# Transformer layer: four gated branches, squared-ReLU feed-forward, final RMS norm

A Trainium2 kernel in Tile, and a series of changes to it. Each change is traced through the code, then its result is given.

The kernel streams packed weight units from DRAM through `next_unit` and `right_unit`, splits each into a high and a low float32r part on the scalar engine and on the vector or Pool engine, and forms every main product with three matmuls in `mm3`. The outputs of the four branches are gated, summed into `merged`, projected, and added to the residual. The second feed-forward product runs as the seven block products of `PRODS`, whose results are added into the residual tiles `xt`. After the last addition to a block its squares are summed into `ssq`; `row_out` then makes the row factor `y`, multiplies by the gain `gf`, and stores the row. Tracked tile dependencies, limited slots per tag, and the edges made by `behind` order the engines.

## The inputs

The reference program's inputs, by name, type and shape:

~~~text
x: float32 [1, 512, 1024]
norm1_g: float32 [1, 1024]
w_in: float32 [1, 1024, 3284]
w_gate: float32 [1, 1024, 4096]
b_gate: float32 [1, 4096]
kv_norm_g: float32 [1, 128]
w_uk: float32 [1, 4, 64, 128]
w_uv: float32 [1, 4, 128, 64]
rel_bias: float32 [32, 4]
w_gk2: float32 [1, 16, 256]
b_gk: float32 [1, 256]
gla_norm_g: float32 [1, 64]
conv_w: float32 [1, 4, 256]
conv_b: float32 [1, 256]
w_rg_a: float32 [1, 4, 64, 64]
b_rg_a: float32 [1, 256]
w_rg_x: float32 [1, 4, 64, 64]
b_rg_x: float32 [1, 256]
lru_lambda: float32 [1, 256]
lb_param: float32 [1, 256]
hgrn_norm_g: float32 [1, 64]
w_br_a: float32 [1, 256, 1024]
w_br_b: float32 [1, 256, 1024]
w_br_c: float32 [1, 256, 1024]
w_br_d: float32 [1, 256, 1024]
w_out: float32 [1, 1024, 1024]
norm2_g: float32 [1, 1024]
w_ff1: float32 [1, 1024, 4096]
w_ff2: float32 [1, 4096, 1024]
final_norm_g: float32 [1024]
~~~

## The kernel

This version passes the check below. Parts that the changes do not touch are left out, as marked.

~~~python
import math
from contextlib import ExitStack, contextmanager
import numpy as np
import concourse.bass as bass
import concourse.tile as tile
from concourse import mybir
F32 = mybir.dt.float32
FR = mybir.dt.float32r
U8 = mybir.dt.uint8
AF = mybir.ActivationFunctionType
OP = mybir.AluOpType
AX = mybir.AxisListType
T = 512
D = 1024
KT = D // 128
DFF = 4 * D
NH = 4
EPS = 1e-6
NEG = -1e30
SENT = -3e38
TOPK = min(256, T // 4)
LB_FLOOR = 1e-20
LN_SHIFT = 40
LEVELS = (32, 16, 8, 4, 2, 1)
TCARGS = {"schedule_with_timeline_sim": True}
NPM_BANKS, NA_BANKS, NG_BANKS = 3, 3, 2
AHEAD = 6
LAG = 3
PIECES = 2
LO0, LO1 = 5, 24
P0 = 4
WARM, WARMN = 10, 128
NZ, NY, NG = 13, 8, 2
PLACE = {"rg0": 212, "kup0": 421, "lg00": 440, "pT00": 521, "lg01": 569, "lg20": 827, "bkt0": 1126}
BANDS = {"dma": 0, "ev": 100000, "split": 200000, "norm": 250000, "C": 300000, "A": 400000, "D": 500000, "B": 600000, "left": 800000,
         "mm": 900000}
IN_SPLITS = (256, 128, 256, 64, 4, 256, 256, 256, 16, 256, 256, 256, 256, 256, 256, 256)
IN_NAMES = ("a_q", "a_ckv", "a_iq", "a_ik", "a_iw", "b_q", "b_k", "b_v", "b_lr", "b_r",
            "c_x", "c_y", "d_q", "d_f", "d_i", "d_g")
IN_OFF = dict(zip(IN_NAMES, np.concatenate([[0], np.cumsum(IN_SPLITS)[:-1]]).tolist()))
FF1 = [j * 16 + 2 * g + kk for g in range(8) for kk in range(2) for j in range(2)]
PRODS = (
    ((1, 0), (1, 1), "11", ((1, 0, 1), (1, 1, -1))),
    ((0, 0), (0, 1), "22", ((0, 0, 1), (0, 1, -1))),
    ((1, 0), (0, 0), "11+12", ((1, 1, 1),)),
    ((0, 0), None, "12+22", ((0, 1, 1), (1, 1, 1))),
    ((1, 1), None, "21+11", ((1, 0, 1), (0, 0, 1))),
    ((0, 0), (1, 1), "11-22", ((1, 1, 1), (0, 0, 1))),
    ((0, 1), (1, 1), "21+22", ((0, 0, 1),)),
)
GATES = (2, 0, 3, 1)
def gate_units(n):
    return [("gate", n, m) for m in range(KT)]
# ... lines 54 to 67 left out
def unit_width(u):
    return 1280 if u[0] == "gate" else 1024
UNITS = unit_list()
UNIT_OF = {u: n for n, u in enumerate(UNITS)}
UNIT_AT = np.concatenate([[0], np.cumsum([128 * unit_width(u) for u in UNITS])]).tolist()
PV = {}
# ... lines 74 to 78 left out
NPV = _n
PM = {"wuk": 0, "wuv": 256, "rga": 512, "rgx": 768, "gk2": 1024}
NPM = 1280
NB = 383
NCN = 384
def t5_bucket_of(n):
    n = np.maximum(np.asarray(n, np.int64), 0)
    nf = np.maximum(n, 16).astype(np.float32)
    large = 16 + (np.log(nf / np.float32(16)) / np.float32(math.log(128 / 16)) * np.float32(16)).astype(np.int32)
    large = np.minimum(large, 31)
    return np.where(n < 16, n, large)
def constants():
    c = np.zeros((128, NCN), np.float32)
    i = np.arange(128)
    c[:, 0:128] = np.eye(128)
    c[:, 128:256] = (i[:, None] // 64 == i[None, :] // 64)
    c[:, 256:384] = np.where(i[None, :] <= i[:, None], 0.0, NEG)
    c2 = np.zeros((33, NB), np.float32)
    d = 255 - np.arange(NB)
    b = t5_bucket_of(d)
    for e in range(NB):
        if d[e] >= 0:
            c2[b[e], e] = 1.0
        else:
            c2[32, e] = NEG
    m = np.zeros((128, len(LEVELS) * 128), np.float32)
    for n, s in enumerate(LEVELS):
        jj, ii = i[:, None], i[None, :]
        cross = (jj // (2 * s) == ii // (2 * s)) & (jj % (2 * s) < s) & (ii % (2 * s) >= s)
        m[:, n * 128:(n + 1) * 128] = cross | ((jj == ii) & (jj % (2 * s) == s))
    return c, c2, m
def body(tc, xT, wts, pv_in, pm_in, relb, cn_in, cn2_in, mk_in, gf_in, outT, dbg=None):
    nc = tc.nc
    V, S, P, G, SY = nc.vector, nc.scalar, nc.tensor, nc.gpsimd, nc.sync
# ... lines 113 to 115 left out
    def band(name):
        old = tc.cur_priority
        tc.cur_priority = bands[name]
        yield
        bands[name] = tc.cur_priority
        tc.cur_priority = old
    cst = es.enter_context(tc.tile_pool(name="cst", bufs=1))
    raws = es.enter_context(tc.tile_pool(name="raws", bufs=2))
    whl = es.enter_context(tc.tile_pool(name="whl", bufs=2 * PIECES))
    psm = es.enter_context(tc.tile_pool(name="psm", bufs=NPM_BANKS, space=bass.MemoryType.PSUM))
    psb = es.enter_context(tc.tile_pool(name="psb", bufs=1, space=bass.MemoryType.PSUM))
    dr = es.enter_context(tc.tile_pool(name="dr", bufs=1, space=bass.MemoryType.DRAM))
    def bank(name):
        return psb.tile([128, T], F32, tag="g", bufs=NG_BANKS, name=name)
    def abank(name):
        return psb.tile([128, T], F32, tag="a", bufs=NA_BANKS, name=name)
    def mbank(name):
        return psm.tile([128, T], F32, tag="m", name=name)
    def dump(name, ap):
        if dbg and name in dbg:
            if ap.dtype == FR:
                ap = ap.bitcast(F32)
            SY.dma_start(dbg[name], ap)
    stream = {"n": 0}
    lo_pick = {"n": 0}
    def next_unit(kind, nblk, parts=1, cuts=1):
        n = stream["n"]
        assert UNITS[n] == kind, (UNITS[n], kind)
        stream["n"] += 1
        w = unit_width(kind)
        src = wts[UNIT_AT[n]:UNIT_AT[n + 1]].rearrange("(p w) -> p w", p=128)
        raw = raws.tile([128, 1280], F32, tag="raw", name=f"raw{n}")
        for i in range(parts):
            c = slice(i * w // parts, (i + 1) * w // parts)
            with band("dma"):
                SY.dma_start(raw[:, c], src[:, c])
        return split(n, raw, w, nblk, cuts)
    def split(n, raw, w, nblk, cuts=1):
        his, los = [], []
        wp = w // PIECES
        bw = w // nblk
        for i in range(PIECES):
            hi = whl.tile([128, 1280 // PIECES], FR, tag="hi", name=f"hi{n}_{i}")
            lo = whl.tile([128, 1280 // PIECES], FR, tag="lo", name=f"lo{n}_{i}")
            for j in range(cuts):
                c = slice(j * wp // cuts, (j + 1) * wp // cuts)
                rc = slice(i * wp + c.start, i * wp + c.stop)
                with band("split"):
                    stream["copy"] = S.copy(hi[:, c], raw[:, rc])
                    eng = G if LO_ENG(n) else V
                    stream["lo"] = eng.tensor_sub(lo[:, c], raw[:, rc], hi[:, c].bitcast(F32))
            for j in range(nblk // PIECES):
                c = slice(j * bw, (j + 1) * bw)
                his.append(hi[:, c])
                los.append(lo[:, c])
        return his, los
    def LO_ENG(n):
        return LO0 <= n < LO1
    main, groups = [], {}
    def mm3(out, lh, ll, rh, rl, start, stop):
        mms = [P.matmul(out, lh, rh, start=start, stop=False),
               P.matmul(out, lh, rl, start=False, stop=False),
               P.matmul(out, ll, rh, start=False, stop=stop)]
        main.extend(mms)
        return mms
    class Branch:
        @staticmethod
        def matmul(group, *a, **k):
            i = P.matmul(*a, **k)
            groups.setdefault(group, []).append(i)
            return i
        @staticmethod
        def transpose(group, *a, **k):
            i = P.transpose(*a, **k)
            groups.setdefault(group, []).append(i)
            return i
    B = Branch
    persist = es.enter_context(tc.tile_pool(name="hn", bufs=1))
    zp = es.enter_context(tc.tile_pool(name="zp", bufs=1))
    early = ExitStack()
    ep = early.enter_context(tc.tile_pool(name="ep", bufs=1))
    def mk_alloc(pool, tag, bufs):
        def alloc(name, dt=F32):
            return pool.tile([128, T], dt, tag=tag, bufs=bufs, name=name)
        return alloc
    zt = mk_alloc(zp, "z", NZ)
    et = mk_alloc(ep, "e", 8)
    with band("dma"):
        pv = cst.tile([128, NPV], F32, name="pv")
        SY.dma_start(pv, pv_in)
    def load_constants():
        cn = cst.tile([128, NCN], F32, name="cn")
        SY.dma_start(cn, cn_in)
        pm = cst.tile([128, NPM], F32, name="pm")
        SY.dma_start(pm, pm_in)
        rb = cst.tile([33, 4], F32, name="rb")
        SY.dma_start(rb, relb)
        b31 = cst.tile([128, 4], F32, name="b31")
        SY.dma_start(b31, bass.AP(tensor=relb.tensor, offset=relb.offset + 31 * 4, ap=[[0, 128], [1, 4]]))
        mk = cst.tile([128, len(LEVELS) * 128], U8, name="mk")
        nmk = len(LEVELS) * 64
        for j in range(2):
            mf = ep.tile([128, T], F32, name=f"mf{j}")
# ... lines 219 to 221 left out
    def pvc(name, j=0):
        c = PV[name] + j
        return pv[:, c:c + 1]
    with band("split"):
        ones = cst.tile([128, 128], F32, name="ones")
        G.memset(ones, 1.0)
        seg = cst.tile([128, T], F32, tag="seg", bufs=1, name="seg")
# ... lines 229 to 232 left out
    with band("split"):
        ones_r = cst.tile([128, 128], FR, name="ones_r")
        V.tensor_copy(ones_r, ones)
        eps = cst.tile([128, 1], F32, name="eps")
        G.memset(eps, EPS)
        lead = cst.tile([128, 32], F32, name="lead")
        G.memset(lead, 0.0)
        G.memset(lead[:, 0:1], 1.0)
        sel = cst.tile([128, 2, 128], FR, name="sel")
# ... lines 242 to 248 left out
        for n in "bd":
            lone[n] = cst.tile([128, 2, 2, 4], F32, name=f"lone{n}")
            G.memset(lone[n], 0.0)
    def behind(later, earlier):
        for i in later:
            for e in earlier:
                tc.add_manual_dep(i.ins, e.ins.name, mybir.DependencyInfo(mybir.DependencyClass.NoSync,
                                                                          mybir.DependencyReason.DATA), reason="order")
    def in_line(mms):
        for a, b in zip(mms, mms[1:]):
            behind([b], [a])
    def sums(ps, w, x, alloc, eng, group="sums"):
        h, l = alloc("smh", FR), alloc("sml", FR)
        S.copy(h, x)
        eng.tensor_sub(l, x, h.bitcast(F32))
        if ps is not None:
            B.matmul(group, ps, w, h, start=True, stop=False)
            B.matmul(group, ps, w, l, start=False, stop=True)
        return h, l
    rs_acts = []
    def rsqrt_newton(name, ps, scale, alloc, before=(), after=()):
        v, t, y = (alloc(name + n)[:, 0:ps.shape[-1]] for n in "vly")
        i1 = S.activation(t, ps, AF.Ln, scale=scale, bias=eps)
        V.tensor_scalar(v, ps, scale, EPS, op0=OP.mult, op1=OP.add)
        i2 = S.activation(y, t, AF.Exp, scale=-0.5)
        behind([i1], after)
        behind(before, [i1, i2])
        rs_acts[:] = [i1, i2]
        V.tensor_mul(t, v, y)
        V.scalar_tensor_tensor(t, t, -0.5, y, op0=OP.mult, op1=OP.mult)
        V.scalar_tensor_tensor(y, t, 1.5, y, op0=OP.add, op1=OP.mult)
        return y
    xs, xh, xl = [], [], []
    def load_x(k):
        x = ep.tile([128, T], F32, name=f"x{k}")
        hl2 = persist.tile([128, 2, T], FR, tag=f"p{k}", name=f"xh{k}")
        h, l = hl2[:, 0], hl2[:, 1]
        with band("dma"):
            SY.dma_start(x, xT[k])
        with band("split"):
            S.activation(h, x, AF.Copy, scale=pvc("g1", k))
            V.scalar_tensor_tensor(l, x, pvc("g1", k), h.bitcast(F32), op0=OP.mult, op1=OP.subtract)
        xs.append(x)
        xh.append(h)
        xl.append(l)
    Z = {}
    def std_tile(kind, name, xh, xl):
        hi, lo = next_unit(kind, unit_width(kind) // 128)
        with band("mm"):
            ps = mbank(f"m_{name}")
            for k in range(KT):
                mm3(ps, hi[k], lo[k], xh[k], xl[k], k == 0, k == KT - 1)
        return (ps, hi, lo) if kind[0] == "gate" else ps
# ... lines 302 to 320 left out
    bones = cst.tile([128, 128], FR, name="bones")
# ... lines 322 to 324 left out
    with band("norm"):
# ... lines 326 to 338 left out
        n1 = lambda name: zp.tile([128, T], F32, tag="rstd", bufs=1, name=name) if name == "n1y" else et(name)
        rstd = rsqrt_newton("n1", ps, 1.0 / D, n1)
        rst = cst.tile([128, 4], F32, name="rst")
        V.tensor_copy(rst, rsqrt_newton("n2", ps2[:, 0:4], 1.0 / D, et))
        dump("rstd", rstd)
    def evict_first(name, ps, in_band="ev"):
        with band(in_band):
            z = zt("z_" + name)
            V.tensor_mul(z, ps, rstd)
            Z[name] = z
            dump("z_" + name, z)
# ... lines 350 to 366 left out
    ap_ = es.enter_context(tc.tile_pool(name="ap", bufs=1, reuse_waits="tile"))
    gp = es.enter_context(tc.tile_pool(name="gp", bufs=1, reuse_waits="tile"))
    yp = es.enter_context(tc.tile_pool(name="yp", bufs=1, reuse_waits="tile"))
    A_TAGS = {"sc": 2, "sn": 2, "L": 4, "pT": 4, "rel": 4, "kup0": 1, "kup1": 1, "vup0": 1, "vup1": 1}
    G_TAGS = {"b": 1, "eb": 1, "qe": 1, "dl": 1, "ktm": 1, "at0": 1, "at1": 1, "k": 1, "g": 1, "q": 1, "w": 5}
    def slots(pool, tags):
        return [(pool, t, n) for t, n in tags.items() for _ in range(n)]
    def at_(tag):
        return mk_alloc(ap_, tag, A_TAGS[tag])
    def yt(name, dt=F32):
        return yp.tile([128, T], dt, tag="y", bufs=NY, name=name)
    def gt_(tag, name, dt=F32):
        tag = {"wl": "w", "dd": "w", "nw": "w", "th": "w"}.get(tag, tag)
        return gp.tile([128, T], dt, tag=tag, bufs=G_TAGS[tag], name=name)
    B_ROLES = {"b": "kup0", "eb": "kup1", "qe": "vup0", "dl": "vup1", "ktm": "sc", "at0": "sc", "at1": "sn", "g": "sn",
               "wl": "rel", "dd": "L", "nw": "L", "th": "pT"}
    def bt_(role, name, dt=F32):
        return at_(B_ROLES[role])(name, dt)
    def in_tile(n, j, scale=1.0):
        ps = std_tile(("in", n, j), f"{n}{j}", xh, xl)
        with band("ev"):
            z = zt(f"z_{n}{j}")
            V.scalar_tensor_tensor(z, ps, scale, rstd, op0=OP.mult, op1=OP.mult)
            Z[f"{n}{j}"] = z
            dump(f"z_{n}{j}", z)
    SH = {}
    ix = {}
    with band("norm"):
        for n in ("iq0", "iq1", "ik"):
            h, l = zt(f"{n}h", FR), yp.tile([128, T], FR, tag="mg", bufs=KT, name=f"{n}l")
# ... lines 397 to 399 left out
    def branch_a():
        with band("A"):
# ... lines 402 to 407 left out
            rvd = dr.tile([4, NB], F32, name="rvd")
            SY.dma_start(rvd, rv)
            rvw = dr.tile([128, 4 * NB], F32, name="rvw")
            a = rvd[:, :]
            SY.dma_start(rvw, bass.AP(tensor=a.tensor, offset=a.offset, ap=[[0, 128], [1, 4 * NB]]))
            toep = cst.tile([128, NH, 256], F32, tag="toep", bufs=1, name="toep")
# ... lines 414 to 417 left out
            iwt = cst.tile([128, 16], F32, name="iwt")
# ... lines 419 to 448 left out
            def select(qt, sc):
                nk = (qt + 1) * 128
                for rnd in range(TOPK // 8):
                    m8 = cst.tile([128, 8], F32, tag="m8", bufs=2, name=f"m8_{qt}_{rnd}")
                    V.max(m8, sc[:, :nk])
                    V.match_replace(sc[:, :nk], m8, sc[:, :nk], SENT)
                sn = at_("sn")(f"sn{qt}")
                V.tensor_scalar(sn[:, :nk], sc[:, :nk], SENT, NEG, op0=OP.not_equal, op1=OP.mult)
                selneg[qt] = sn
# ... lines 458 to 484 left out
            def attend(qt):
                nk = (qt + 1) * 128
                for j in range(2):
# ... lines 488 to 495 left out
                    for i, lg in enumerate(lgs):
                        h = 2 * j + i
                        L = at_("L")(f"L{qt}{h}")
                        nm = cst.tile([128, 1], F32, tag="nm", bufs=4, name=f"nm{qt}{h}")
# ... lines 500 to 509 left out
                        sm = cst.tile([128, 1], F32, tag="sm", bufs=4, name=f"sm{qt}{h}")
# ... lines 511 to 547 left out
    def split_y(name, y):
        h = yt(name + "h", FR)
        l = yt(name + "l", FR)
        S.copy(h, y)
        V.tensor_sub(l, y, h.bitcast(F32))
        return h, l
    def branch_c():
        with band("C"):
            c = lambda n: cst.tile([128, 2], F32, name="c_" + n)
# ... lines 557 to 574 left out
            TAGS = [dict(xc="b", ta="eb", tx="qe", a="at0", a2="at1", th="dl", hs="ktm", y2="w"),
                    dict(xc="k", ta="g", tx="q", a="w", a2="w", th="w", hs="w", y2="w")]
            ct = lambda n, j: gt_(TAGS[j][n], f"{n}{j}")
            XC, TA, TX, E = [], [], [], []
# ... lines 579 to 645 left out
    def gla(pre, gt_, bank, F, q, k, g, sc, vtok, gn, r, out_h, out_l):
# ... lines 647 to 668 left out
        st = cst.tile([128, 192], F32, tag=f"{pre}st{F if pre == 'b' else 0}", bufs=1, name=f"{pre}S{F}")
# ... lines 670 to 776 left out
        def finish(more=()):
            th = gt_("th", f"{pre}th{F}")
            behind([S.activation(th, r, AF.Tanh)], acts + list(more))
            V.scalar_tensor_tensor(th, th, 1.0, r, op0=OP.add, op1=OP.mult)
            G.tensor_mul(ob, ob, th)
            dump(f"y{pre}{F}", ob)
            h, l = split_y(f"{pre}y{F}", ob)
            out_h.append(h)
            out_l.append(l)
        return finish, i_ln
    def branch_d():
        with band("D"):
            c = lambda n: cst.tile([128, 2], F32, name="d_" + n)
# ... lines 790 to 806 left out
            for F in range(2):
# ... lines 808 to 820 left out
                acts.append(S.activation(d1, d1, AF.Exp, scale=-1.0))
                acts.append(S.activation(d1, d1, AF.Ln, bias=1.0))
                V.tensor_scalar(y0, y0, c2[:, F:F + 1], c1[:, F:F + 1], op0=OP.add, op1=OP.max)
                G.tensor_add(y0, y0, d1)
                dump(f"logf{F}", y0)
                acts.append(S.activation(l1, l1, AF.Exp, scale=-1.0))
                V.scalar_tensor_tensor(t, z, 0.0, t, op0=OP.is_le, op1=OP.max)
                G.tensor_mul(t, t, l1)
                G.tensor_scalar(t, t, one[:, F:F + 1], dk[:, F:F + 1], op0=OP.mult, op1=OP.add)
                dump(f"dk{F}", t)
                zq = Z[f"d_q{F}"]
                th = gt_("q", f"dth{F}")
                i_silu = S.activation(th, zq, AF.Tanh)
                if F == 0:
                    behind(acts[1:], acts[:1])
                    behind([i_silu], acts[1:])
                else:
                    behind(acts, [i_ln])
                    behind([i_silu], acts)
                    fin(acts)
                V.scalar_tensor_tensor(th, th, 1.0, zq, op0=OP.add, op1=OP.mult)
                fin, i_ln = gla("d", gt_, bank, F, th, t, y0, 1.0, vtok(1), pvc("hgrng"), Z[f"d_g{F}"], yh, yl)
            fin()
            SH[3] = (yh, yl)
    def branch_b():
        with band("B"):
            yh, yl = [], []
            for F in range(2):
# ... lines 849 to 851 left out
                z, t = alloc("g", f"bz{F}"), alloc("th", f"bt{F}")
                V.tensor_scalar(z, ps, pvc("bgk", F), None, op0=OP.add)
                S.activation(t, z, AF.Abs)
                acts = [S.activation(t, t, AF.Exp, scale=-1.0), S.activation(t, t, AF.Ln, bias=1.0)]
                V.scalar_tensor_tensor(z, z, 0.0, t, op0=OP.min, op1=OP.subtract)
                dump(f"logal{F}", z)
                fin, i_ln = gla("b", alloc, bk, F, Z[f"b_q{F}"], Z[f"b_k{F}"], z, 1.0 / 16.0, vtok(0), pvc("glag"),
                    Z[f"b_r{F}"], yh, yl)
                fin()
            SH[1] = (yh, yl)
    hbg = cst.tile([128, 32], F32, name="hbg")
    V.tensor_scalar_mul(hbg, pv[:, PV["bgate"]:PV["bgate"] + 32], 0.5)
    right = {how: dr.tile([512, 2048], F32, name=f"right{n}") for n, (_, _, how, _) in enumerate(PRODS) if len(how) > 2}
    def whole(ij):
        n = UNIT_OF["ff2", int(ij[0]) - 1, int(ij[1]) - 1, 0]
        return wts[UNIT_AT[n]:UNIT_AT[n] + 512 * 2048].rearrange("(p w) -> p w", p=512)
    pieces = [(how, slice(c * 128, (c + 1) * 128)) for _, _, how, _ in PRODS if "+" in how for c in range(4)]
    def begin_sum(n, after):
        how, rows = pieces[n]
        with band("ev"):
            behind([S.dma_start(right[how][rows], whole(how[:2])[rows])], after)
    def add_sum(n, after):
        how, rows = pieces[n]
        with band("ev"):
            behind([G.dma_start(right[how][rows], whole(how[3:])[rows], accum_op=OP.add, max_dma_last_dim=4096)], after)
    merged = [yp.tile([128, T], F32, tag="mg", bufs=KT, name=f"mg{m}") for m in range(KT)]
    i_gate = []
    def gates(n, is_first, last):
        mh, ml = [], []
        for m in range(KT):
            ps, hi, lo = std_tile(("gate", n, m), f"gt{n}{m}", xh, xl)
            with band("ev"):
                gt = yp.tile([128, T], F32, tag="gt", bufs=NG, name=f"gt{n}{m}")
                step = GATES.index(n) * KT + m
                if 2 <= step < 2 + len(pieces):
                    begin_sum(step - 2, i_gate or [stream["copy"]])
                V.tensor_mul(gt, ps, rstd)
                i_gate[:] = [S.activation(gt, gt, AF.Tanh, scale=0.5, bias=hbg[:, n * 8 + m:n * 8 + m + 1])]
            yh, yl = SH[n]
            with band("mm"):
                ps = mbank(f"m_br{n}{m}")
                for k in range(2):
                    mm3(ps, hi[KT + k], lo[KT + k], yh[k], yl[k], k == 0, k == 1)
            with band("ev"):
                if is_first:
                    V.scalar_tensor_tensor(merged[m], gt, 1.0, ps, op0=OP.add, op1=OP.mult)
                else:
                    V.scalar_tensor_tensor(gt, gt, 1.0, ps, op0=OP.add, op1=OP.mult)
                    i_add = G.tensor_add(merged[m], merged[m], gt)
                    if step >= 16 and step % 2 == 0:
                        add_sum((step - 16) // 2, [i_add])
                if last is not None:
                    dump(f"mg{m}", merged[m])
                    h, l = last(f"mgh{m}", FR), last(f"mgl{m}", FR)
                    S.activation(h, merged[m], AF.Copy, scale=0.5)
                    V.scalar_tensor_tensor(l, merged[m], 0.5, h.bitcast(F32), op0=OP.mult, op1=OP.subtract)
                    mh.append(h)
# ... lines 909 to 914 left out
    for n in ("d_f", "d_q"):
        for j in range(2):
            in_tile(n, j, 1.0 if n == "d_f" else 0.5)
    vt = {}
    for n in range(2):
        for j in range(2):
            hi, lo = next_unit(("in_v", n, j), 4)
            with band("mm"):
                if j == 0:
                    pss = [mbank(f"m_v{n}{c}") for c in range(2)]
                for kk in range(4):
                    k = 4 * j + kk
                    for c in range(4):
                        cc = slice(c * 128, (c + 1) * 128)
                        mms = mm3(pss[c // 2][:, c % 2 * 256:(c % 2 + 1) * 256], xh[k][:, cc], xl[k][:, cc], hi[kk], lo[kk],
                                  k == 0 and c % 2 == 0, k == KT - 1 and c % 2 == 1)
                        if k == 0 and c % 2 == 0:
                            i_clear = mms[0]
                        elif k == 0:
                            behind(mms, [i_clear])
        with band("ev"):
            for c in range(2):
                v = zt(f"vt{n}{c}")
                for i in range(2):
                    S.activation(v[:, i * 256:(i + 1) * 256], pss[c][:, i * 256:(i + 1) * 256], AF.Copy,
                                 scale=rst[:, 2 * c + i:2 * c + i + 1])
                vt[n, c] = v
                dump(f"vt{n}{c}", v)
    def vtok(n):
        return [vt[n, c // 2][:, c % 2 * 256:(c % 2 + 1) * 256] for c in range(4)]
    for j in range(2):
        in_tile("d_g", j, 0.5)
    branch_d()
    gates(2, True, None)
    for n, s in (("b_q", 0.125), ("b_k", 1.0), ("b_r", 0.5)):
        for j in range(2):
            in_tile(n, j, s)
    branch_b()
    gates(0, False, None)
    gates(3, False, None)
    a_slots = slots(ap_, A_TAGS)
    def place(lst):
        it = iter(lst)
        def alloc(name, dt=F32):
            pool, tag, n = next(it)
            return pool.tile([128, T], dt, tag=tag, bufs=n, name=name)
        return alloc
# ... lines 962 to 964 left out
    yy = lambda name, dt=F32: yp.tile([128, T], dt, tag="y", bufs=NY, name=name)
    x2, fh, fl = [], [], []
    acc = x2a("acc2")
    for m in range(KT):
        hi, lo = next_unit(("out", m), KT)
        with band("dma"):
            xr = yp.tile([128, T], F32, tag="gt", bufs=NG, name=f"xr{m}")
# ... lines 972 to 976 left out
        with band("ev"):
# ... lines 978 to 981 left out
            f2 = persist.tile([128, 2, T], FR, tag=f"p{m}", name=f"fh{m}")
            h, l = f2[:, 0], f2[:, 1]
            S.activation(h, x2[m], AF.Copy, scale=pvc("g2", m))
            V.scalar_tensor_tensor(l, x2[m], pvc("g2", m), h.bitcast(F32), op0=OP.mult, op1=OP.subtract)
            fh.append(h)
            fl.append(l)
            if m == 0:
                S.activation(acc, x2[m], AF.Square)
            else:
                sq = yy(f"s2{m}")
                S.activation(sq, x2[m], AF.Square)
                i_acc = G.tensor_add(acc, acc, sq)
                if m % 2:
                    add_sum(8 + m // 2, [i_acc])
    xt, r2 = {}, {}
    def turn():
        for t in range(4):
            for j in range(2):
                with band("mm"):
                    ps = bank(f"xt{t}{j}")
                    for c in range(4):
                        P.transpose(ps[:, c * 128:(c + 1) * 128], x2[4 * j + c][:, t * 128:(t + 1) * 128], ident)
                with band("ev"):
                    xt[t, j] = yp.tile([128, T], F32, tag="mg", bufs=KT, name=f"xt{t}{j}")
                    S.copy(xt[t, j], ps)
        with band("mm"):
            ps = bank("ms2")
            for t in range(4):
                P.matmul(ps[:, t:t + 1], acc[:, t * 128:(t + 1) * 128], ones[:, 0:1], start=True, stop=True)
        with band("ev"):
            r = cst.tile([128, 8], F32, name="r2")
            V.tensor_scalar(r[:, 4:8], ps[:, 0:4], 1.0 / D, EPS, op0=OP.mult, op1=OP.add)
            V.reciprocal(r[:, 0:4], r[:, 4:8])
            V.tensor_scalar_mul(r[:, 4:8], r[:, 0:4], -1.0)
            for t in range(4):
                r2[t, 1], r2[t, -1] = r[:, t:t + 1], r[:, 4 + t:5 + t]
    hid = place(slots(zp, {"z": NZ, "rstd": 1}) + a_slots + [g_slots[9], g_slots[0]])
    singles = g_slots[1:9] + g_slots[10:] + [(yp, "gt", NG)] * 2 + [(cst, "seg", 1)]
    turns = {"left": 0, "raw": 0}
    H, left = {}, {}
    def prepare_left(n, g, after=()):
        plus, minus = PRODS[n][0:2]
        t = H[plus, g]
        if minus is not None:
            with band("left"):
                t = yy(f"q{n}{g}")
                behind([V.tensor_sub(t, H[plus, g], H[minus, g])], after[1:])
        left[n, g] = t
    def split_left(n, g, after=()):
        t = left[n, g]
        with band("left"):
            k = turns["left"] % 12
            turns["left"] += 1
            if k < 8:
                h, l = (pool.tile([128, T], FR, tag=tag, bufs=bufs, name=f"l{n}{g}{'hl'[i]}")
                        for i, (pool, tag, bufs) in enumerate(singles[2 * k:2 * k + 2]))
            else:
                h = persist.tile([128, 2, T], FR, tag=f"p{k - 8}", name=f"l{n}{g}")
                h, l = h[:, 0], h[:, 1]
            behind([S.copy(h, t)], after[:1])
            behind([V.tensor_sub(l, t, h.bitcast(F32))], after[1:])
            left[n, g] = h, l
    def difference(c):
        with band("left"):
            a, b = yy(f"da{c}"), yy(f"db{c}")
            rows = slice(c * 32, (c + 1) * 32)
            v = lambda ap: ap[rows].rearrange("a (b w) -> (a b) w", w=512)
            how = "11-22"
            SY.dma_start(a, v(whole(how[:2])))
            SY.dma_start(b, v(whole(how[3:])))
            i_sub = G.tensor_sub(a, a, b)
            G.dma_start(v(right[how]), a)
        return i_sub
    i_ln = None
    for n, f in enumerate(FF1):
        j, g, kk = f // 16, f % 16 // 2, f % 2
        ps = std_tile(("ff1", f), f"f{f}", fh, fl)
        with band("ev"):
            if kk == 0:
                for i in range(2):
                    H[(i, j), g] = hid(f"hd{i}{j}{g}")
            t = yy(f"t{f}")
            S.activation(t, ps, AF.Relu)
            for i in range(2):
                c = slice(i * 256, (i + 1) * 256)
                V.scalar_tensor_tensor(H[(i, j), g][:, kk * 256:(kk + 1) * 256], ps[:, c], 0.0, t[:, c],
                                       op0=OP.max, op1=OP.mult)
            if n == 2:
                turn()
        if j == 1 and kk == 1:
            prepare_left(0, g)
            split_left(0, g)
        if n % 2 and n // 2 < 16:
            i_sub = difference(n // 2)
            if n // 2 < 4:
                add_sum(12 + n // 2, [i_sub])
    with band("ev"):
        i_ln = S.preload_act_table_set("natural_log_exp_and_others")
        behind([i_ln], i_gate)
    def right_unit(n, g):
        how = PRODS[n][2]
        if len(how) > 2:
            src = right[how][g * 64:(g + 1) * 64].rearrange("a (b w) -> (a b) w", w=1024)
        else:
            src = whole(how)[g * 64:(g + 1) * 64].rearrange("a (b w) -> (a b) w", w=1024)
        k = turns["raw"] % 6
        turns["raw"] += n > 0
        if n == 0 and g % 3 == 2:
            raw = cst.tile([128, D], F32, tag="toep", bufs=1, name=f"w{n}{g}")
        elif n == 0 or k % 3 == 0:
            raw = raws.tile([128, 1280], F32, tag="raw", name=f"w{n}{g}")[:, 0:1024]
        else:
            raw = persist.tile([128, 2, T], F32, tag=f"p{(4, 5, 6, 7)[k // 3 * 2 + k % 3 - 1]}", name=f"w{n}{g}")
            raw = raw.rearrange("p a b -> p (a b)")
        with band("dma"):
            SY.dma_start(raw, src)
        return split(len(UNITS) + n * 8 + g, raw, 1024, 2)
    ssq = cst.tile([128, 8], F32, name="ssq")
    def row_out(t):
        v = cst.tile([128, 4], F32, tag="fv", bufs=2, name=f"fv{t}")
        s, l, y, u = (v[:, i:i + 1] for i in range(4))
        V.tensor_add(s, ssq[:, 2 * t:2 * t + 1], ssq[:, 2 * t + 1:2 * t + 2])
        S.activation(l, s, AF.Ln, scale=1.0 / D, bias=eps)
        V.tensor_scalar(s, s, 1.0 / D, EPS, op0=OP.mult, op1=OP.add)
        S.activation(y, l, AF.Exp, scale=-0.5)
        V.tensor_mul(u, s, y)
        V.scalar_tensor_tensor(u, u, -0.5, y, op0=OP.mult, op1=OP.mult)
        V.scalar_tensor_tensor(y, u, 1.5, y, op0=OP.add, op1=OP.mult)
        for j in range(2):
            o = yy(f"out{t}{j}")
            if j in pre.get(t, ()):
                S.activation(o, pre[t][j], AF.Copy, scale=y)
            else:
                V.scalar_tensor_tensor(o, xt[t, j], y, gf[:, j * 512:(j + 1) * 512], op0=OP.mult, op1=OP.mult)
            SY.dma_start(outT[t, :, j * 512:(j + 1) * 512], o)
    todo = {}
    for _, _, _, outs in PRODS:
        for i, j, _ in outs:
            todo[i, j] = todo.get((i, j), 0) + 1
    pre = {}
    for n, (_, _, _, outs) in enumerate(PRODS):
        if n == 1:
            with band("dma"):
                gf = cst.tile([128, D], F32, tag="toep", bufs=1, name="gf")
                SY.dma_start(gf, bass.AP(tensor=gf_in.tensor, offset=gf_in.offset, ap=[[0, 128], [1, D]]))
        with band("mm"):
            pss = [(mbank if n % 2 else abank)(f"m_g{n}{t}") for t in range(2)]
        blocks, mms = {}, []
        order = [(k, t) for k in range(16) for t in range(2)]
        if n == len(PRODS) - 1:
            order = order[:-2 * LAG] + sorted(order[-2 * LAG:], key=lambda o: o[::-1])
        for k, t in order:
            if k not in blocks:
                hi, lo = right_unit(n, k // 2)
                lh, ll = left[n, k // 2]
                for kk in range(2):
                    c = slice(kk * 256, (kk + 1) * 256)
                    blocks[k + kk] = lh[:, c], ll[:, c], hi[kk], lo[kk]
                after = [stream["copy"], stream["lo"]]
                q = n * 8 + k // 2
                if q + 8 < len(PRODS) * 8:
# ... lines 1143 to 1145 left out
            with band("mm"):
                lh_, ll_, hi_, lo_ = blocks[k]
                c = slice(t * 128, (t + 1) * 128)
                mms += mm3(pss[t], lh_[:, c], ll_[:, c], hi_, lo_, k == 0, k == 15)
        if n == len(PRODS) - 1:
            in_line(mms[-6 * LAG:])
        for i, j, sign in outs:
            todo[i, j] -= 1
        for t in range(2):
            for i, j, sign in outs:
                tt = 2 * i + t
                with band("ev"):
                    if todo[i, j]:
                        o = yy(f"o{n}{tt}{j}")
                        S.activation(o, pss[t], AF.Copy, scale=r2[tt, sign])
                        G.dma_start(xt[tt, j], o, accum_op=OP.add)
                        continue
                    V.scalar_tensor_tensor(xt[tt, j], pss[t], r2[tt, sign], xt[tt, j], op0=OP.mult, op1=OP.add)
                    S.activation(yy(f"sq{tt}{j}"), xt[tt, j], AF.Square, accum_out=ssq[:, 2 * tt + j:2 * tt + j + 1])
                    if (i, j) == (0, 1):
                        pre[tt] = {1: yy(f"pre{tt}")}
                        G.tensor_mul(pre[tt][1], xt[tt, j], gf[:, 512:1024])
                    if todo[i, 0] == 0 and todo[i, 1] == 0:
                        row_out(tt)
    for g, n in PLACE.items():
        behind(groups[g], [main[n]])
    es.close()
def pack(inp):
    f = {k: np.asarray(v) for k, v in inp.items()}
    w_in, w_gate, w_out = f["w_in"][0], f["w_gate"][0], f["w_out"][0]
    ff1, ff2 = f["w_ff1"][0], f["w_ff2"][0]
    br = [f[f"w_br_{c}"][0] for c in "abcd"]
    dt = w_in.dtype
    def cols(n, a=0, b=None):
        o = IN_OFF[n]
        return w_in[:, o + a:o + (b if b is not None else IN_SPLITS[IN_NAMES.index(n)])]
    wide = np.zeros((D, 512), dt)
    wide[:, 0:128] = cols("a_ckv")
# ... lines 1184 to 1189 left out
    def kt(a):
        return a.reshape(-1, 128, a.shape[1]).transpose(1, 0, 2).reshape(128, -1)
    for n, u in enumerate(UNITS):
        if u[0] == "in_first":
            a = wide[u[1] * 256:(u[1] + 1) * 256]
        elif u[0] == "in":
            a = cols(u[1], u[2] * 128, (u[2] + 1) * 128)
        elif u[0] == "in_v":
            a = vw[u[2] * 512:(u[2] + 1) * 512, u[1] * 256:(u[1] + 1) * 256]
        elif u[0] == "gate":
            c = u[1] * D + u[2] * 128
            a = np.concatenate([w_gate[:, c:c + 128], br[u[1]][:, u[2] * 128:(u[2] + 1) * 128]])
        elif u[0] == "out":
            a = w_out[:, u[1] * 128:(u[1] + 1) * 128]
        elif u[0] == "ff1":
            a = ff1[:, u[1] * 128:(u[1] + 1) * 128]
        else:
            r = u[1] * 2048 + u[3] * 256
            a = ff2[r:r + 256, u[2] * 512:(u[2] + 1) * 512]
        w[UNIT_AT[n]:UNIT_AT[n + 1]] = kt(a).reshape(-1)
    pv = np.empty((128, NPV), dt)
    def put(name, a):
        pv[:, PV[name]:PV[name] + a.shape[1]] = a
    def col(a):
        return a.reshape(-1, 128).T
# ... lines 1215 to 1238 left out
    return {"xT": np.ascontiguousarray(f["x"][0].T).reshape(KT, 128, T), "wts": w, "pv": pv, "pm": pm,
            "relb": relb, "cn": cn, "cn2": cn2, "mk": mk, "gf": f["final_norm_g"].reshape(1, D)}
def kernel(**inputs):
    import concourse.bacc as _bacc
# ... lines 1243 to 1245 left out
    for name, a in pack(inputs).items():
        a = np.ascontiguousarray(a)
        arrays[f"in_{name}_dram"] = a
        args.append(nc.dram_tensor(f"in_{name}_dram", a.shape, mybir.dt.from_np(a.dtype), kind="ExternalInput").ap())
    args.append(nc.dram_tensor("out_0_dram", (4, 128, D), F32, kind="ExternalOutput").ap())
# ... lines 1251 to 1256 left out
~~~

## The check

Each version is built for the chip and then run in the instruction-level simulator with its race detector on. The run must end, and the outputs must be finite and agree with the reference within bounds. A version can fail by a data race (a PSUM bank conflict among them), a semaphore race, a deadlock, NaN or inf, wrong values, a read of memory that it has not written, or a refusal by the build. The simulator fills memory that was never written with NaN and refuses most reads of bytes that still belong to an earlier tile. Tile gives a tile its slot at its first write; tiles of one tag take their slots in the order in which the code first writes them, while other ready work may be reordered; a deadlock over slots is found when the kernel is built.

## Change 1, to the kernel above

~~~diff
--- before.py
+++ after.py
@@ -1096,20 +1096,28 @@
         with band("dma"):
             SY.dma_start(raw, src)
         return split(len(UNITS) + n * 8 + g, raw, 1024, 2)
-    ssq = cst.tile([128, 8], F32, name="ssq")
-    def row_out(t):
+    ssq = cst.tile([128, 12], F32, name="ssq")
+    def factor(t):
         v = cst.tile([128, 4], F32, tag="fv", bufs=2, name=f"fv{t}")
-        s, l, y, u = (v[:, i:i + 1] for i in range(4))
-        V.tensor_add(s, ssq[:, 2 * t:2 * t + 1], ssq[:, 2 * t + 1:2 * t + 2])
-        S.activation(l, s, AF.Ln, scale=1.0 / D, bias=eps)
-        V.tensor_scalar(s, s, 1.0 / D, EPS, op0=OP.mult, op1=OP.add)
-        S.activation(y, l, AF.Exp, scale=-0.5)
+        s, y, u = (v[:, i:i + 1] for i in range(3))
+        q = ssq[:, 3 * t:3 * t + 3]
+        if t == 1:
+            i1 = V.tensor_scalar(s, q[:, 1:2], q[:, 2:3], q[:, 0:1], op0=OP.add, op1=OP.add)
+        else:
+            i1 = V.tensor_add(s, q[:, 1:2], q[:, 0:1])
+        S.activation(u, s, AF.Ln)
+        S.activation(y, u, AF.Exp, scale=-0.5)
         V.tensor_mul(u, s, y)
         V.scalar_tensor_tensor(u, u, -0.5, y, op0=OP.mult, op1=OP.mult)
         V.scalar_tensor_tensor(y, u, 1.5, y, op0=OP.add, op1=OP.mult)
+        return y
+    def row_out(t):
+        y = factor(t)
         for j in range(2):
             o = yy(f"out{t}{j}")
-            if j in pre.get(t, ()):
+            if t == 0:
+                G.tensor_scalar(o, pre[t][j], y, None, op0=OP.mult)
+            elif j in pre.get(t, ()):
                 S.activation(o, pre[t][j], AF.Copy, scale=y)
             else:
                 V.scalar_tensor_tensor(o, xt[t, j], y, gf[:, j * 512:(j + 1) * 512], op0=OP.mult, op1=OP.mult)
@@ -1124,6 +1132,8 @@
             with band("dma"):
                 gf = cst.tile([128, D], F32, tag="toep", bufs=1, name="gf")
                 SY.dma_start(gf, bass.AP(tensor=gf_in.tensor, offset=gf_in.offset, ap=[[0, 128], [1, D]]))
+            with band("left"):
+                V.tensor_scalar_mul(gf, gf, math.sqrt(D))
         with band("mm"):
             pss = [(mbank if n % 2 else abank)(f"m_g{n}{t}") for t in range(2)]
         blocks, mms = {}, []
@@ -1160,11 +1170,19 @@
                         S.activation(o, pss[t], AF.Copy, scale=r2[tt, sign])
                         G.dma_start(xt[tt, j], o, accum_op=OP.add)
                         continue
-                    V.scalar_tensor_tensor(xt[tt, j], pss[t], r2[tt, sign], xt[tt, j], op0=OP.mult, op1=OP.add)
-                    S.activation(yy(f"sq{tt}{j}"), xt[tt, j], AF.Square, accum_out=ssq[:, 2 * tt + j:2 * tt + j + 1])
-                    if (i, j) == (0, 1):
-                        pre[tt] = {1: yy(f"pre{tt}")}
-                        G.tensor_mul(pre[tt][1], xt[tt, j], gf[:, 512:1024])
+                    sq = yy(f"sq{tt}{j}")
+                    n_half = 2 if (tt, j) == (1, 0) else 1
+                    for k in range(n_half):
+                        c = slice(k * 512 // n_half, (k + 1) * 512 // n_half)
+                        V.scalar_tensor_tensor(xt[tt, j][:, c], pss[t][:, c], r2[tt, sign], xt[tt, j][:, c],
+                                               op0=OP.mult, op1=OP.add)
+                        at = 3 * tt + (0 if j else 1 + k)
+                        S.activation(sq[:, c], xt[tt, j][:, c], AF.Square, accum_out=ssq[:, at:at + 1])
+                    if j == 1:
+                        V.tensor_scalar_add(ssq[:, 3 * tt:3 * tt + 1], ssq[:, 3 * tt:3 * tt + 1], D * EPS)
+                    if j == 1 and i == 0 or (tt, j) == (0, 0):
+                        pre.setdefault(tt, {})[j] = yy(f"pre{tt}{j}")
+                        G.tensor_mul(pre[tt][j], xt[tt, j], gf[:, j * 512:(j + 1) * 512])
                     if todo[i, 0] == 0 and todo[i, 1] == 0:
                         row_out(tt)
     for g, n in PLACE.items():
~~~

The change scales `gf` by `math.sqrt(D)`, computes the row factor from unscaled sums in a wider `ssq`, halves one eviction, and makes more products ahead in `pre`. Two things are to be checked: whether the scale in `gf` and the `D * EPS` added to `ssq` match what `factor` computes, and whether every `ssq` column and `pre` entry is written before `factor` and `row_out` read it.

`gf` becomes sqrt(1024) = 32 times the gain. In the final eviction of a row's `j == 1` block, `D * EPS` = 1.024e-3 is added once to column `3 * tt`. `factor` adds this column to the others, so `s` is sum + 1024·EPS, and `y` is s^-0.5 after `AF.Ln`, `AF.Exp` and one Newton step. That equals (sum/1024 + EPS)^-0.5 divided by 32. Every output takes one factor of `gf`, in `pre` or in `V.scalar_tensor_tensor`, so the 32 cancels.

Block (0,1) is final at `n == 3`, (1,0) at 4, (1,1) at 5 and (0,0) at 6. Rows 2 and 3 therefore reach `row_out` at 5, rows 0 and 1 at 6, each after both halves.

Column `3 * tt` is written for `j == 1` and `3 * tt + 1` for `j == 0`; only `(tt, j) == (1, 0)` has two pieces, writing columns 4 and 5. `factor(1)` reads 3, 4 and 5, the other rows read only their first two. `pre[0][1]` and `pre[1][1]` date from `n == 3`, and `pre[0][0]` is made just before `row_out(0)`.

Verdict: it passes the check.

Result: the version passed the check.

## Change 2, to the kernel above

~~~diff
--- before.py
+++ after.py
@@ -1075,9 +1075,6 @@
             i_sub = difference(n // 2)
             if n // 2 < 4:
                 add_sum(12 + n // 2, [i_sub])
-    with band("ev"):
-        i_ln = S.preload_act_table_set("natural_log_exp_and_others")
-        behind([i_ln], i_gate)
     def right_unit(n, g):
         how = PRODS[n][2]
         if len(how) > 2:
~~~

The change deletes the `preload_act_table_set` call for `natural_log_exp_and_others` and the ordering edge that placed it behind `i_gate`. Two things are to be checked: whether the `AF.Ln` and `AF.Exp` activations in `row_out` still run with a table set that holds them, and whether no later code needs the instruction that `i_ln` named.

`row_out` issues `S.activation(l, s, AF.Ln, scale=1.0 / D, bias=eps)` and then `S.activation(y, l, AF.Exp, scale=-0.5)`. The deleted call wrote no tile; it only asked for a table set early. The Trainium skill, page "ScalarE: Activation LUTs", states that a compiler pass puts a load before every activation that needs one, and that this set holds both functions.

The code already runs both functions without this call. `rsqrt_newton` issues `AF.Ln` and `AF.Exp` to make `rstd`, every gate's `AF.Tanh` reads a product with `rstd`, and the deleted call stood behind such a gate through `i_gate`. Those two activations thus ran ahead of it. Removing the call leaves the table loads to that compiler pass and changes no operand of these activations.

`i_ln = None` still binds the outer name. `branch_d` and `branch_b` assign an `i_ln` of their own from `gla`, and `behind(acts, [i_ln])` reads that local one. The product loop takes its edges from `after = [stream["copy"], stream["lo"]]`. In `row_out`, `AF.Ln` reads `s` and `AF.Exp` reads `l`, so data alone orders them.

Verdict: it passes the check.

Result: the version passed the check.

## Change 3, on top of change 1

This one passes the check and is taken as given; some later changes start from it.

~~~diff
--- before.py
+++ after.py
@@ -31,7 +31,7 @@
 P0 = 4
 WARM, WARMN = 10, 128
 NZ, NY, NG = 13, 8, 2
-PLACE = {"rg0": 212, "kup0": 421, "lg00": 440, "pT00": 521, "lg01": 569, "lg20": 827, "bkt0": 1126}
+PLACE = {"kup0": 384, "dkt0": 510, "pT00": 516, "pT20": 812, "pT21": 818}
 BANDS = {"dma": 0, "ev": 100000, "split": 200000, "norm": 250000, "C": 300000, "A": 400000, "D": 500000, "B": 600000, "left": 800000,
          "mm": 900000}
 IN_SPLITS = (256, 128, 256, 64, 4, 256, 256, 256, 16, 256, 256, 256, 256, 256, 256, 256)
@@ -1097,6 +1097,7 @@
             SY.dma_start(raw, src)
         return split(len(UNITS) + n * 8 + g, raw, 1024, 2)
     ssq = cst.tile([128, 12], F32, name="ssq")
+    ends, early_out = {}, []
     def factor(t):
         v = cst.tile([128, 4], F32, tag="fv", bufs=2, name=f"fv{t}")
         s, y, u = (v[:, i:i + 1] for i in range(3))
@@ -1106,19 +1107,31 @@
         else:
             i1 = V.tensor_add(s, q[:, 1:2], q[:, 0:1])
         S.activation(u, s, AF.Ln)
-        S.activation(y, u, AF.Exp, scale=-0.5)
+        i2 = S.activation(y, u, AF.Exp, scale=-0.5)
+        ends[t] = i2
         V.tensor_mul(u, s, y)
         V.scalar_tensor_tensor(u, u, -0.5, y, op0=OP.mult, op1=OP.mult)
         V.scalar_tensor_tensor(y, u, 1.5, y, op0=OP.add, op1=OP.mult)
         return y
+    late = []
     def row_out(t):
         y = factor(t)
-        for j in range(2):
+        todo_out = [(t, j, y) for j in range(2)]
+        if t == 0:
+            late.append(todo_out.pop())
+        if t == 1:
+            todo_out = late + todo_out
+        for t, j, y in todo_out:
             o = yy(f"out{t}{j}")
-            if t == 0:
+            if t == 0 and j == 0:
                 G.tensor_scalar(o, pre[t][j], y, None, op0=OP.mult)
             elif j in pre.get(t, ()):
-                S.activation(o, pre[t][j], AF.Copy, scale=y)
+                i_o = S.activation(o, pre[t][j], AF.Copy, scale=y)
+                if t == 0:
+                    early_out.append(i_o)
+                elif t == 1:
+                    behind(early_out, [ends[1]])
+                    behind([i_o], early_out)
             else:
                 V.scalar_tensor_tensor(o, xt[t, j], y, gf[:, j * 512:(j + 1) * 512], op0=OP.mult, op1=OP.mult)
             SY.dma_start(outT[t, :, j * 512:(j + 1) * 512], o)
~~~

## Change 4, on top of change 3

~~~diff
--- before.py
+++ after.py
@@ -1097,7 +1097,6 @@
             SY.dma_start(raw, src)
         return split(len(UNITS) + n * 8 + g, raw, 1024, 2)
     ssq = cst.tile([128, 12], F32, name="ssq")
-    ends, early_out = {}, []
     def factor(t):
         v = cst.tile([128, 4], F32, tag="fv", bufs=2, name=f"fv{t}")
         s, y, u = (v[:, i:i + 1] for i in range(3))
@@ -1107,8 +1106,7 @@
         else:
             i1 = V.tensor_add(s, q[:, 1:2], q[:, 0:1])
         S.activation(u, s, AF.Ln)
-        i2 = S.activation(y, u, AF.Exp, scale=-0.5)
-        ends[t] = i2
+        S.activation(y, u, AF.Exp, scale=-0.5)
         V.tensor_mul(u, s, y)
         V.scalar_tensor_tensor(u, u, -0.5, y, op0=OP.mult, op1=OP.mult)
         V.scalar_tensor_tensor(y, u, 1.5, y, op0=OP.add, op1=OP.mult)
@@ -1126,12 +1124,7 @@
             if t == 0 and j == 0:
                 G.tensor_scalar(o, pre[t][j], y, None, op0=OP.mult)
             elif j in pre.get(t, ()):
-                i_o = S.activation(o, pre[t][j], AF.Copy, scale=y)
-                if t == 0:
-                    early_out.append(i_o)
-                elif t == 1:
-                    behind(early_out, [ends[1]])
-                    behind([i_o], early_out)
+                S.activation(o, pre[t][j], AF.Copy, scale=y)
             else:
                 V.scalar_tensor_tensor(o, xt[t, j], y, gf[:, j * 512:(j + 1) * 512], op0=OP.mult, op1=OP.mult)
             SY.dma_start(outT[t, :, j * 512:(j + 1) * 512], o)
~~~

The change removes `ends` and `early_out` with their ordering edges, while row 0's second output still waits in `late` for `row_out(1)`. Two things are to be checked: whether the scalar copies into the output tiles are correctly ordered by their data dependencies alone, and whether the tiles taken through `yy` can be first written in code order without a deadlock.

`S.activation(o, pre[t][j], AF.Copy, scale=y)` reads a tile that `G.tensor_mul` wrote and a column that the last vector instruction of `factor` wrote, and `SY.dma_start` then reads `o`. All three links are tracked tile accesses. The delayed entry in `late` carries `(0, 1, y)` with row 0's own `y`. The factor tiles come in the order `fv2`, `fv3`, `fv0`, `fv1` over two slots, so `fv1` can take the one that row 2 or row 3 gives back, and `fv0` keeps its slot until the copy in `row_out(1)` has read it. The removed edges carried no data.

At `n == 6` the `y` tiles are first written in this order: `sq00`, `pre00`, `out00`, `sq10`, `out01`, `out10`, `out11`. With `pre01` and `pre11`, kept since `n == 3`, that makes nine tiles on `NY` = 8 slots.

`sq00` is only an output of `AF.Square`, so its slot is free once that ends, and `out00` is free after its store. `out01` needs only `pre01` and row 0's `y`, both made earlier. Each of these waits points backward in the code, so no circle can close.

Verdict: it passes the check.

Result: the version passed the check.

## Change 5, on top of change 3

~~~diff
--- before.py
+++ after.py
@@ -1113,15 +1113,9 @@
         V.scalar_tensor_tensor(u, u, -0.5, y, op0=OP.mult, op1=OP.mult)
         V.scalar_tensor_tensor(y, u, 1.5, y, op0=OP.add, op1=OP.mult)
         return y
-    late = []
     def row_out(t):
         y = factor(t)
-        todo_out = [(t, j, y) for j in range(2)]
-        if t == 0:
-            late.append(todo_out.pop())
-        if t == 1:
-            todo_out = late + todo_out
-        for t, j, y in todo_out:
+        for j in range(2):
             o = yy(f"out{t}{j}")
             if t == 0 and j == 0:
                 G.tensor_scalar(o, pre[t][j], y, None, op0=OP.mult)
~~~

The change removes `late`, so `row_out(0)` issues both of its outputs itself, and keeps the edges made through `ends` and `early_out`. Two things are to be checked: whether the edge from `ends[1]` to the copy into `out01` agrees with the first-write order of the `y` tiles, `sq10` included, and whether each output half is made with its own row's `y`.

In `row_out(0)` the copy into `out01` is `S.activation(o, pre[t][j], AF.Copy, scale=y)` and is appended to `early_out`. `row_out(1)` later calls `behind(early_out, [ends[1]])`, so this copy must follow row 1's `AF.Exp`, which `ends[1]` names.

That `AF.Exp` reads `u` from `AF.Ln`, which reads `s`, and for row 1 `s` adds `ssq` columns 3, 4 and 5. Columns 4 and 5 are `accum_out` of the two `AF.Square` activations into `sq10`, and the first of these is the first write of `sq10`.

Without `late`, the code writes the `y` tiles at `n == 6` as `sq00`, `pre00`, `out00`, `out01`, `sq10`, `out10`, `out11`. Tiles of one tag are first written in that order, so `sq10` must wait for the first write of `out01`. The circle is closed: the copy into `out01` waits for `ends[1]`, `ends[1]` for the squares, the squares for `sq10`, and `sq10` for `out01`. Each half does use its own row's `y`, but no schedule exists, and the build cannot finish.

Verdict: it deadlocks.

Result: the version deadlocked.

~~~text
DeadlockException: Deadlock detected!
  line 1276, in kernel: with tile.TileContext(nc, **TCARGS) as tc:
~~~

## Change 6, on top of change 1

~~~diff
--- before.py
+++ after.py
@@ -1052,7 +1052,6 @@
             i_sub = G.tensor_sub(a, a, b)
             G.dma_start(v(right[how]), a)
         return i_sub
-    i_ln = None
     for n, f in enumerate(FF1):
         j, g, kk = f // 16, f % 16 // 2, f % 2
         ps = std_tile(("ff1", f), f"f{f}", fh, fl)
@@ -1075,9 +1074,6 @@
             i_sub = difference(n // 2)
             if n // 2 < 4:
                 add_sum(12 + n // 2, [i_sub])
-    with band("ev"):
-        i_ln = S.preload_act_table_set("natural_log_exp_and_others")
-        behind([i_ln], i_gate)
     def right_unit(n, g):
         how = PRODS[n][2]
         if len(how) > 2:
~~~

The change deletes the `preload_act_table_set` call, its edge behind `i_gate`, and the outer initialization of `i_ln`. Two things are to be checked: whether `AF.Ln` and `AF.Exp` in `factor` run with a table set that contains them, and whether every remaining use of `i_ln` refers to a name that its own function assigns.

`factor` runs `S.activation(u, s, AF.Ln)` and `S.activation(y, u, AF.Exp, scale=-0.5)`. The deleted call produced no data; it selected a table set in advance. The Trainium skill, page "ScalarE: Activation LUTs", states that a compiler pass inserts a load before any activation that needs one and that `natural_log_exp_and_others` contains both functions. The tables are thus in place without the call, and since `AF.Exp` reads the `u` that `AF.Ln` wrote, the pair keeps its order.

`branch_d` assigns `fin, i_ln = gla(...)` in its loop, so `i_ln` is local there. `behind(acts, [i_ln])` sits in the branch taken for `F == 1`, after `F == 0` has bound it. `branch_b` assigns its own in the same way.

`gla` ends with `return finish, i_ln`. Both branches are called before the line `i_ln = None` was ever executed in the version it starts from, so `gla` cannot have taken its value from that outer name. The deleted `behind([i_ln], i_gate)` read the outer name; the product loop builds its edges from `stream["copy"]` and `stream["lo"]`.

Verdict: it passes the check.

Result: the version passed the check.
